# Where the decay/gate low-rank activations and lower bounds are issued in the queue-driven schedule, and how their readers wait for them

A Trainium2 kernel in Tile, reviewed for correctness before it was run.

## The reference

~~~python
import jax, jax.numpy as jnp
from jax import lax
import numpy as np
D_MODEL = 2048
BATCH = 1
SEQ = 512
DEPTH = 1
CHUNK = 64
D_RWKV = D_MODEL // 2
D_HGRN = D_MODEL - D_RWKV
RWKV_HEAD = 64
RWKV_HEADS = D_RWKV // RWKV_HEAD
DECAY_RANK = max(32, int(round(1.8 * D_RWKV ** 0.5 / 32)) * 32)
A_RANK = max(32, int(round(1.8 * D_RWKV ** 0.5 / 32)) * 32)
VRES_RANK = max(32, int(round(1.3 * D_RWKV ** 0.5 / 32)) * 32)
HGRN_EXPAND = 128
HGRN_HEADS = D_HGRN // HGRN_EXPAND
HGRN_HEAD_V = D_HGRN // HGRN_HEADS
RWKV_COLS = 4 * D_RWKV + DECAY_RANK + A_RANK
HGRN_COLS = 4 * D_HGRN
IN_COLS = RWKV_COLS + HGRN_COLS
ALPHA = (2 * DEPTH) ** 0.25
BETA = (8 * DEPTH) ** -0.25
LN_EPS = 1e-5
GN_EPS = 64e-5
RMS_EPS = 1e-5
LB_FLOOR = 1e-30
kernel_name = "rwkv7_hgrn2_parallel_deepnorm"
def _heads(t, n):
    return t.reshape(t.shape[:-1] + (-1, n))
def _layer_norm(x, w, b):
    x = x.astype(jnp.float32)
    mu = jnp.mean(x, -1, keepdims=True)
    var = jnp.mean(jnp.square(x - mu), -1, keepdims=True)
    return (x - mu) * lax.rsqrt(var + LN_EPS) * w + b
def _token_shift(y, mu):
    y_prev = jnp.pad(y, ((0, 0), (1, 0), (0, 0)))[:, :-1]
    return y + mu * (y_prev - y)
def _rwkv7_scan(r, w, k, v, a_vec, b_vec):
    Bsz, T, H, N = r.shape
    def step(S, inp):
        r_t, w_t, k_t, v_t, a_t, b_t = inp
        sa = jnp.einsum('bhij,bhj->bhi', S, a_t)
        S = S * w_t[:, :, None, :] + sa[..., None] * b_t[:, :, None, :] + v_t[..., None] * k_t[:, :, None, :]
        return S, jnp.einsum('bhij,bhj->bhi', S, r_t)
    S0 = jnp.zeros((Bsz, H, N, N), jnp.float32)
    xs = tuple(jnp.moveaxis(t, 1, 0) for t in (r, w, k, v, a_vec, b_vec))
    _, o = lax.scan(step, S0, xs)
    return jnp.moveaxis(o, 0, 1)
def _rwkv7_branch(rw, v_first, w0, w_up, a0, a_up, k_k, k_a, r_k, gn_w, gn_b, v_mix):
    r, k, v, z, wd, ad = jnp.split(
        rw, [D_RWKV, 2 * D_RWKV, 3 * D_RWKV, 4 * D_RWKV, 4 * D_RWKV + DECAY_RANK], axis=-1)
    w_raw = w0 + jnp.tanh(wd) @ w_up
    decay = jnp.exp(-jnp.exp(-jax.nn.softplus(-w_raw) - 0.5))
    a = jax.nn.sigmoid(a0 + ad @ a_up)
    if v_mix is None:
        v_first = v
    else:
        v0, v_down, v_up = v_mix
        v = v + (v_first - v) * jax.nn.sigmoid(v0 + (v @ v_down) @ v_up)
    kk = _heads(k * k_k, RWKV_HEAD)
    kk = kk / jnp.maximum(jnp.sqrt(jnp.sum(kk * kk, -1, keepdims=True)), 1e-12)
    k = k * (1.0 + (a - 1.0) * k_a)
    rh, kh, vh = _heads(r, RWKV_HEAD), _heads(k, RWKV_HEAD), _heads(v, RWKV_HEAD)
    ah = _heads(a, RWKV_HEAD)
    o = _rwkv7_scan(rh, _heads(decay, RWKV_HEAD), kh, vh, -kk, kk * ah)
    mu = jnp.mean(o, -1, keepdims=True)
    var = jnp.mean(jnp.square(o - mu), -1, keepdims=True)
    o = (o - mu) * lax.rsqrt(var + GN_EPS) * _heads(gn_w, RWKV_HEAD) + _heads(gn_b, RWKV_HEAD)
    o = o + jnp.sum(rh * kh * _heads(r_k, RWKV_HEAD), -1, keepdims=True) * vh
    return o.reshape(rw.shape[:-1] + (D_RWKV,)) * jax.nn.silu(z), v_first
def _hgrn2_chunkwise(q, log_f, k, i):
    Bsz, T, H, DK = q.shape
    DV = i.shape[-1]
    NC = T // CHUNK
    def to_chunks(t):
        return jnp.moveaxis(t.reshape(Bsz, NC, CHUNK, H, t.shape[-1]), 1, 0)
    causal = jnp.tril(jnp.ones((CHUNK, CHUNK), bool))[None, :, :, None, None]
    def step(S, inp):
        q_c, lf_c, k_c, i_c = inp
        b = jnp.cumsum(lf_c, axis=1)
        diff = b[:, :, None] - b[:, None, :]
        decay = jnp.where(causal, jnp.exp(jnp.where(causal, diff, 0.0)), 0.0)
        att = jnp.einsum('btshd,bshd->btsh', q_c[:, :, None] * decay, k_c)
        o_intra = jnp.einsum('btsh,bshv->bthv', att, i_c)
        o_inter = jnp.einsum('bthd,bhdv->bthv', q_c * jnp.exp(b), S)
        b_last = b[:, -1]
        k_dec = k_c * jnp.exp(b_last[:, None] - b)
        S = S * jnp.exp(b_last)[..., None] + jnp.einsum('bshd,bshv->bhdv', k_dec, i_c)
        return S, o_intra + o_inter
    S0 = jnp.zeros((Bsz, H, DK, DV), jnp.float32)
    _, o = lax.scan(step, S0, (to_chunks(q), to_chunks(log_f), to_chunks(k), to_chunks(i)))
    return jnp.moveaxis(o, 0, 1).reshape(Bsz, T, H, DV)
def _hgrn2_branch(hg, lb, g_norm_w):
    q, f_raw, i_in, z = jnp.split(hg, 4, axis=-1)
    q = jax.nn.silu(q)
    log_lb = jnp.log(jnp.maximum(lb, LB_FLOOR))
    log_f = jnp.logaddexp(log_lb, jnp.log1p(-lb) + jax.nn.log_sigmoid(f_raw))
    k = (1.0 - lb) * jax.nn.sigmoid(-f_raw)
    o = _hgrn2_chunkwise(_heads(q, HGRN_EXPAND), _heads(log_f, HGRN_EXPAND),
                         _heads(k, HGRN_EXPAND), _heads(i_in, HGRN_HEAD_V))
    o = o * lax.rsqrt(jnp.mean(o * o, -1, keepdims=True) + RMS_EPS)
    return o.reshape(hg.shape[:-1] + (D_HGRN,)) * g_norm_w * jax.nn.silu(z)
def setup_inputs(seed: int = 0) -> dict:
    key = jax.random.key(seed)
    ks = jax.random.split(key, 24)
    L, L1 = DEPTH, DEPTH - 1
    def nrm(k, shape, s):
        return s * jax.random.normal(k, shape, jnp.float32)
    x = nrm(ks[0], (BATCH, SEQ, D_MODEL), 1.0)
    col_scale = jnp.concatenate([
        jnp.ones((2 * D_RWKV,), jnp.float32), jnp.full((D_RWKV,), BETA, jnp.float32),
        jnp.ones((D_RWKV + DECAY_RANK + A_RANK,), jnp.float32),
        jnp.ones((2 * D_HGRN,), jnp.float32), jnp.full((D_HGRN,), BETA, jnp.float32),
        jnp.ones((D_HGRN,), jnp.float32)])
    w_in = nrm(ks[1], (L, D_MODEL, IN_COLS), D_MODEL ** -0.5) * col_scale
    shift_mu = jax.random.uniform(ks[2], (L, RWKV_COLS), jnp.float32)
    ramp = (jnp.arange(D_RWKV, dtype=jnp.float32) / (D_RWKV - 1)) ** 0.85
    w_decay0 = -6.0 + 5.0 * ramp + nrm(ks[3], (L, D_RWKV), 0.1)
    w_decay_up = nrm(ks[4], (L, DECAY_RANK, D_RWKV), 0.3 * DECAY_RANK ** -0.5)
    a0 = nrm(ks[5], (L, D_RWKV), 0.1)
    a_up = nrm(ks[6], (L, A_RANK, D_RWKV), 0.3 * A_RANK ** -0.5)
    k_k = 0.85 + nrm(ks[7], (L, D_RWKV), 0.05)
    k_a = 1.0 + nrm(ks[8], (L, D_RWKV), 0.05)
    r_k = nrm(ks[9], (L, D_RWKV), 0.1)
    ln_x_w = 1.0 + nrm(ks[10], (L, D_RWKV), 0.05)
    ln_x_b = nrm(ks[11], (L, D_RWKV), 0.02)
    v_mix0 = 1.0 + nrm(ks[12], (L1, D_RWKV), 0.1)
    v_mix_down = nrm(ks[13], (L1, D_RWKV, VRES_RANK), D_RWKV ** -0.5)
    v_mix_up = nrm(ks[14], (L1, VRES_RANK, D_RWKV), 0.3 * VRES_RANK ** -0.5)
    lb_logits = nrm(ks[15], (L, D_HGRN), 0.5)
    g_norm_w = 1.0 + nrm(ks[16], (L, D_HGRN), 0.05)
    w_out = nrm(ks[17], (L, D_MODEL, D_MODEL), BETA * D_MODEL ** -0.5)
    ln_w = 1.0 + nrm(ks[18], (L, D_MODEL), 0.05)
    ln_b = nrm(ks[19], (L, D_MODEL), 0.02)
    return {"x": x, "w_in": w_in, "shift_mu": shift_mu, "w_decay0": w_decay0,
            "w_decay_up": w_decay_up, "a0": a0, "a_up": a_up, "k_k": k_k, "k_a": k_a,
            "r_k": r_k, "ln_x_w": ln_x_w, "ln_x_b": ln_x_b, "v_mix0": v_mix0,
            "v_mix_down": v_mix_down, "v_mix_up": v_mix_up, "lb_logits": lb_logits,
            "g_norm_w": g_norm_w, "w_out": w_out, "ln_w": ln_w, "ln_b": ln_b}
def reference(x, w_in, shift_mu, w_decay0, w_decay_up, a0, a_up, k_k, k_a, r_k, ln_x_w, ln_x_b,
              v_mix0, v_mix_down, v_mix_up, lb_logits, g_norm_w, w_out, ln_w, ln_b):
    out_dtype = x.dtype
    lb_sm = jax.nn.softmax(lb_logits.astype(jnp.float32), axis=0)
    lower_bounds = jnp.cumsum(lb_sm, axis=0) - lb_sm[0]
    h = x.astype(jnp.float32)
    v_first = None
    for l in range(DEPTH):
        proj = jnp.einsum('btd,dc->btc', h, w_in[l].astype(jnp.float32))
        rw = _token_shift(proj[..., :RWKV_COLS], shift_mu[l])
        hg = proj[..., RWKV_COLS:]
        v_mix = None if l == 0 else (v_mix0[l - 1], v_mix_down[l - 1], v_mix_up[l - 1])
        o_rwkv, v_first = _rwkv7_branch(rw, v_first, w_decay0[l], w_decay_up[l], a0[l], a_up[l],
                                        k_k[l], k_a[l], r_k[l], ln_x_w[l], ln_x_b[l], v_mix)
        o_hgrn = _hgrn2_branch(hg, lower_bounds[l], g_norm_w[l])
        y = jnp.einsum('btc,cd->btd', jnp.concatenate([o_rwkv, o_hgrn], axis=-1), w_out[l])
        h = _layer_norm(ALPHA * h + y, ln_w[l], ln_b[l])
    return h.astype(out_dtype)
_drawn_inputs = setup_inputs
def setup_inputs(seed=0):
    import zlib
    import numpy as np
    out = dict(_drawn_inputs(seed))
    spreads = {}
    factors = {'w_decay_up': 8.0,
     'a0': 7.257,
     'a_up': 2.748,
     'k_k': 27.567,
     'k_a': 6.839,
     'ln_x_w': 7.21,
     'ln_x_b': 33.036,
     'g_norm_w': 5.662,
     'ln_b': 2.918}
    for name, (base, spread) in spreads.items():
        noise = np.random.default_rng([zlib.crc32(name.encode()), seed]).standard_normal(out[name].shape)
        drawn = base * np.exp(spread * noise) if base else spread * noise
        out[name] = __import__('jax').numpy.asarray(drawn.astype(out[name].dtype))
    for name, factor in factors.items():
        out[name] = (out[name] * factor).astype(out[name].dtype)
    return out
~~~

## The kernel before

This version read memory that it had not written, or went out of bounds:

~~~text
RuntimeError: Attempt to read data for sbuf tensor wa_296 (id: 55) accessed memory that's uninitialized
~~~

~~~python
import math
import concourse.bass as bass
import concourse.tile as tile
from concourse import mybir
from concourse._compat import with_exitstack
F32 = mybir.dt.float32
F32R = mybir.dt.float32r
U8 = mybir.dt.uint8
AF = mybir.ActivationFunctionType
ALU = mybir.AluOpType
AX = mybir.AxisListType
PSUM = bass.MemoryType.PSUM
P = 128
T = 512
D = 2048
KT = D // P
DR = 1024
NPAIR = 8
NHEAD = 8
C = 64
NCH = T // C
LEVELS = (1, 2, 4, 8, 16, 32, 64)
DECAY = math.exp(-0.5)
ALPHA = 2.0 ** 0.25
LN_EPS = 1e-5
GN_EPS = 64e-5
RMS_EPS = 1e-5
HALF = 1024
PC_MU, PC_W0, PC_A0, PC_KK, PC_KA, PC_RK, PC_GW, PC_GB, PC_LB, PC_HW, NPC = (
    0, 33, 41, 49, 57, 65, 73, 81, 89, 97, 105)
def _order():
    o = [("w", 0)]
    for g in range(NPAIR // 2):
        for p in (2 * g, 2 * g + 1):
            o += [("k", p), ("r", p), ("v", p)]
            if g:
                o.append(("z", p - 2))
        o += [("q", 2 * g), ("f", 2 * g), ("g", 2 * g), ("i", g)]
        o += [("q", 2 * g + 1), ("f", 2 * g + 1), ("g", 2 * g + 1)]
    return o + [("z", NPAIR - 2), ("z", NPAIR - 1)]
SETS = {AF.Sigmoid: "sigmoid", AF.Tanh: "sigmoid", AF.Exp: "exp", AF.Ln: "exp"}
class Plan:
    HOP = 0.12
    LEAD = 0.05
    SLACK = 0.6
    EARLY = 0.1
    def __init__(self, room):
        self.clock = {"pe": 0.0, "dve": 0.0, "act": 0.0, "pool": 0.0}
        self.table = None
        self.queues = []
        self.ready, self.busy = {}, {}
        self.room = room
        self.slots = {tag: [0.0] * n for tag, n in room.items()}
    def start(self, e, op):
        t = 0.0
        for r in op.reads:
            if r in self.ready:
                x, by = self.ready[r]
                t = max(t, x if by == e else x + self.HOP)
        for w in op.writes:
            x, by = self.busy.get(w, (0.0, e))
            if e != "pe" or by is None:
                t = max(t, x if by == e else x + self.HOP)
        return t
    def best(self, op):
        c = []
        for e, cost, f in op.ways:
            if op.table and op.table != self.table:
                cost += 1.3
            r = self.start(e, op)
            s = max(r, self.clock[e])
            c.append((s + cost, s, r, e, f))
        return min(c, key=lambda x: x[0])
    def issue(self, op, way=None):
        end, s, r, e, f = way or self.best(op)
        f()
        if op.table:
            self.table = op.table
        self.clock[e] = end
        for w in op.writes:
            self.ready[w] = (end, e)
            self.busy[w] = (end, e)
        for x in op.reads:
            if self.busy.get(x, (0.0, e))[0] <= end:
                self.busy[x] = (end, e)
    def queue(self):
        self.queues.append([])
        return self.queues[-1]
    def add(self, queue, gen):
        queue.append([gen, None, False])
    def free(self, tag, n=1):
        return len(self.slots[tag]) >= n
    def step(self, th):
        now = self.clock["pe"]
        gen, item, held = th
        if not held:
            item = next(gen, StopIteration)
            if item is StopIteration:
                th[0] = None
                return True
            th[1:] = item, True
        if callable(item):
            if not item():
                return False
        else:
            way = self.best(item)
            end, s, r, e, f = way
            if e == "pe":
                if r > now + self.LEAD:
                    return False
            elif s > now + self.SLACK or r > max(self.clock[e], now) + self.EARLY:
                return False
            self.issue(item, way)
        th[2] = False
        return True
    def pump(self):
        moved = False
        for q in self.queues:
            while q and self.step(q[0]):
                moved = True
                if q[0][0] is None:
                    q.pop(0)
        return moved
    def until(self, test):
        idle = 0
        while not test():
            if self.pump():
                idle = 0
            else:
                self.clock["pe"] += 0.05
                idle += 1
                if idle > 4000:
                    raise RuntimeError("no thread can go on")
    def run(self, gen):
        for item in gen:
            if callable(item):
                self.until(item)
            else:
                self.issue(item)
class Op:
    def __init__(self, ways, reads, writes, table=None):
        def key(ap):
            return getattr(ap, "tensor", ap).name
        self.ways, self.table = ways, table
        self.reads, self.writes = [key(a) for a in reads], [key(a) for a in writes]
@with_exitstack
def mixer_kernel(ctx, tc, x_t, x_r, w_all, par, up, ln_wb, consts, hmask, out):
    nc = tc.nc
    pe, sc_e, dve, pool = nc.tensor, nc.scalar, nc.vector, nc.gpsimd
    cpool = ctx.enter_context(tc.tile_pool(name="cpool", bufs=1))
    spool = ctx.enter_context(tc.tile_pool(name="spool", bufs=1))
    ppool = ctx.enter_context(tc.tile_pool(name="ppool", bufs=1, space=PSUM))
    dpool = ctx.enter_context(tc.tile_pool(name="dpool", bufs=1, space=bass.MemoryType.DRAM))
    ctx.enter_context(tc.manual_schedule())
    uid = [0]
    def nm(s):
        uid[0] += 1
        return f"{s}{uid[0]}"
    PBUFS = {"main": 4, "acc": 2, "mix": 2}
    BUFS = {"t": 16, "q4": 6, "big": 1, "inv": 2, "ia": 1, "g": 5, "wr": 3, "wh": 3, "wl": 3, "pf": 1,
            "pc": 4, "up": 1, "mv": 4, "rs": 8, "scan": 2, "sm": 2, "sq": 1, "tot": 2}
    plan = Plan({**BUFS, **PBUFS})
    tags = {}
    def st(tag, shape, dt=F32):
        return spool.tile(shape, dt, tag=tag, name=nm(tag), bufs=BUFS[tag])
    def take(tag, shape=(P, T), dt=F32):
        if not plan.free(tag):
            raise RuntimeError(f"no room: {tag}")
        at = min(plan.slots[tag])
        plan.slots[tag].remove(at)
        if tag in PBUFS:
            t = ppool.tile(list(shape), dt, tag=tag, name=nm(tag), bufs=PBUFS[tag])
        else:
            t = st(tag, list(shape), dt)
        name = t.tensor.name
        plan.busy[name] = (at, None)
        tags[name] = tag
        return t
    def drop(*tiles):
        for t in tiles:
            name = t.tensor.name
            plan.slots[tags.pop(name)].append(plan.busy[name][0])
    def room(**need):
        return lambda: all(plan.free(tag, n) for tag, n in need.items())
    def has(S, *names):
        return lambda: all(n in S for n in names)
    def landed(*tiles):
        names = [getattr(t, "tensor", t).name for t in tiles]
        def test():
            now = plan.clock["pe"] + plan.LEAD
            if not plan.free("mix") or min(plan.slots["mix"]) + plan.HOP > now:
                return False
            return all(plan.ready.get(n, (0.0, None))[0] + plan.HOP <= now for n in names)
        return test
    def size(ap):
        n = 1
        for s in ap.shape[1:]:
            n *= s
        return n
    def mm(o, l, r, start=True, stop=True, **kw):
        return Op([("pe", max(size(l), size(r), 64) / 600.0,
                    lambda: pe.matmul(o, l, r, start=start, stop=stop, **kw))], [l, r], [o])
    def tr(o, i):
        return Op([("pe", 0.22, lambda: pe.transpose(o, i, ident))], [i], [o])
    def act_way(o, i, f, scale=1.0, bias=0.0):
        cost = 0.15 + size(o) * 0.00084
        if f == AF.Copy:
            return "act", cost, lambda: sc_e.activation(o, i, f, scale=scale)
        return "act", cost, lambda: sc_e.activation(o, i, f, scale=scale, bias=bias)
    def act(o, i, f, scale=1.0, bias=0.0):
        return Op([act_way(o, i, f, scale, bias)], [i], [o], SETS.get(f))
    def dve_op(reads, o, f, n=None, per=0.00105):
        return Op([("dve", 0.08 + (n or size(o)) * per, f)], reads, [o])
    def tt(o, a, b, f=ALU.mult):
        return dve_op([a, b], o, lambda: dve.tensor_tensor(o, a, b, f))
    def ts(o, a, s1, s2, f1, f2=None):
        if f2 is None:
            return dve_op([a], o, lambda: dve.tensor_scalar(o, a, s1, None, f1), per=0.0008)
        return dve_op([a], o, lambda: dve.tensor_scalar(o, a, s1, s2, f1, f2), per=0.0008)
    def stt(o, a, s, b, f1, f2):
        return dve_op([a, b], o, lambda: dve.scalar_tensor_tensor(o, a, s, b, f1, f2))
    def red(o, i):
        return dve_op([i], o, lambda: dve.tensor_reduce(o, i, AX.X, ALU.add), size(i))
    def cpred(o, m, i):
        return dve_op([i], o, lambda: dve.copy_predicated(o, m, i))
    def dtr(o, i):
        return dve_op([i], o, lambda: dve.transpose(o, i))
    def memset(o, v):
        return Op([("pool", 0.1, lambda: pool.memset(o, v))], [], [o])
    def copy(o, i, scale=1.0):
        if scale != 1.0:
            f = lambda: dve.tensor_scalar(o, i, scale, None, ALU.mult)
        else:
            f = lambda: dve.tensor_copy(o, i)
        return Op([act_way(o, i, AF.Copy, scale), ("dve", 0.08 + size(o) * 0.00105, f)], [i], [o])
    splits = plan.queue()
    evacs = plan.queue()
    def split(hi, lo, raw):
        yield act(hi, raw, AF.Copy)
        yield tt(lo, raw, hi.bitcast(F32), ALU.subtract)
    xh = spool.tile([P, KT, T], F32R, tag="xh", name="xh", bufs=1)
    xl = spool.tile([P, KT, T], F32R, tag="xl", name="xl", bufs=1)
    raws, parts = {}, {}
    nload = w_all.shape[0]
    QT = HALF // 2
    def load(j):
        if j < nload and j not in raws:
            raws[j] = st("wr", [P, HALF])
            nc.sync.dma_start(raws[j], w_all[j])
    def ready(i, tags=("wh", "wl")):
        if i < 2 * nload and i not in parts:
            load(i // 2)
            parts[i] = tuple(st(t, [P, QT], F32R) for t in tags)
            plan.add(splits, split(*parts[i], raws[i // 2][:, i % 2 * QT : i % 2 * QT + QT]))
    def three(ps, lh, ll, rh, rl, first, last):
        n = size(rh)
        for i, (l, r) in enumerate(((lh, rh), (lh, rl), (ll, rh))):
            plan.clock["pe"] += n / 2370.0
            pe.matmul(ps, l, r, start=first and i == 0, stop=last and i == 2)
            plan.pump()
        if last:
            plan.ready[ps.tensor.name] = plan.busy[ps.tensor.name] = (plan.clock["pe"], "pe")
    def by_now(t):
        e = plan.ready.get(t.tensor.name)
        return e is not None and e[0] + plan.HOP <= plan.clock["pe"]
    def part(i, width):
        ready(i)
        hi, lo = parts[i]
        plan.until(lambda: by_now(lo))
        load(i // 2 + 1)
        load(i // 2 + 2)
        return (hi.rearrange("p (k c) -> p k c", c=width), lo.rearrange("p (k c) -> p k c", c=width))
    def main_ps():
        plan.until(lambda: plan.free("main") and min(plan.slots["main"]) + plan.HOP <= plan.clock["pe"])
        return take("main")
    def proj(u):
        ps = main_ps()
        for j in range(4):
            hi, lo = part(4 * u + j, P)
            for kk in range(4):
                if kk == 1:
                    ready(4 * u + j + 1)
                k = 4 * j + kk
                three(ps, hi[:, kk], lo[:, kk], xh[:, k], xl[:, k], k == 0, k == KT - 1)
        return ps
    def rows(q, width, lh, ll, order=range(KT), hook=None):
        pss = []
        per = QT // width
        for j in range(KT // per):
            if hook:
                hook(j)
            hi, lo = part(q + j, width)
            for t in range(4):
                if j == 0:
                    pss.append(main_ps()[:, :width])
                if t == 1:
                    ready(q + j + 1)
                sl = slice(t * P, t * P + P)
                for kk in range(per):
                    n = j * per + kk
                    k = order[n]
                    three(pss[t], lh[:, k, sl], ll[:, k, sl], hi[:, kk], lo[:, kk], n == 0, n == KT - 1)
        return pss
    nunit = [0]
    def unit(n=1):
        u = nunit[0]
        nunit[0] += n
        return u
    cst = cpool.tile([P, 4 * P + T], F32, tag="cst", name="cst")
    ident = cst[:, 0:P]
    ones_blk = cst[:, P : 2 * P]
    ones_all = cst[:, 2 * P : 3 * P]
    mask_r = cst[:, 3 * P : 4 * P]
    reset = cst[:, 4 * P : 4 * P + T]
    hm = cpool.tile([P, 64 * len(LEVELS)], U8, tag="hm", name="hm")
    pr = cpool.tile([P, NPC], F32, tag="pr", name="pr")
    om = cpool.tile([P, 33], F32, tag="om", name="om")
    oka = cpool.tile([P, 8], F32, tag="oka", name="oka")
    eps = cpool.tile([P, 3], F32, tag="eps", name="eps")
    lw = cpool.tile([P, 6, 8], F32, tag="lw", name="lw")
    olb, lbm = lw[:, 4], lw[:, 5]
    def pcol(base, p):
        return pr[:, base + p : base + p + 1]
    def load_constants():
        nc.sync.dma_start(pr, par)
        nc.sync.dma_start(cst, consts)
        raw = st("t", [P, T])
        nc.sync.dma_start(raw[:, : 64 * len(LEVELS)], hmask)
        return raw
    def constants(raw):
        yield ts(om, pr[:, PC_MU : PC_MU + 33], -1.0, 1.0, ALU.mult, ALU.add)
        yield ts(oka, pr[:, PC_KA : PC_KA + 8], -1.0, 1.0, ALU.mult, ALU.add)
        for i, e in enumerate((LN_EPS, GN_EPS, RMS_EPS)):
            yield memset(eps[:, i : i + 1], e)
        raw = raw[:, : 64 * len(LEVELS)]
        yield dve_op([raw], hm, lambda: dve.tensor_copy(hm, raw))
    def lower_bounds():
        l = pr[:, PC_LB : PC_LB + 8]
        yield tt(lw[:, 0], l, l, ALU.max)
        yield tt(lw[:, 1], l, lw[:, 0], ALU.subtract)
        yield act(lw[:, 1], lw[:, 1], AF.Exp)
        yield dve_op([lw], lw, lambda: dve.reciprocal(lw[:, 2], lw[:, 1]), 8)
        yield tt(lw[:, 2], lw[:, 2], lw[:, 1])
        yield tt(lw[:, 3], lw[:, 2], lw[:, 2], ALU.subtract)
        yield ts(lw[:, 4], lw[:, 3], -1.0, 1.0, ALU.mult, ALU.add)
        yield ts(lw[:, 5], lw[:, 3], 1e-30, None, ALU.max)
    def chunks(t):
        return t.rearrange("p (c s) -> p c s", s=C)
    RESERVE = 4
    def evac_room(n=1):
        return lambda: plan.free("t", n + RESERVE)
    def shift(ps, col, put):
        def run():
            yield evac_room()
            t = take("t")
            yield act(t, ps, AF.Identity, scale=om[:, col : col + 1])
            yield stt(t[:, 1:], ps[:, : T - 1], pcol(PC_MU, col), t[:, 1:], ALU.mult, ALU.add)
            drop(ps)
            put(t)
        plan.add(evacs, run())
    gated = [None] * KT
    SPILL = (0, 1, 2, 3, 4, 5, 8, 9, 10, 11, 12, 13)
    spill = dpool.tile([len(SPILL), P, T], F32, tag="spill", name="spill")
    def put_gated(k, g):
        gated[k] = g
        if k in SPILL:
            nc.gpsimd.dma_start(spill[SPILL.index(k)], g)
            drop(g)
    scores = {}
    def rwkv_prep(S, p):
        yield room(t=3, q4=2, up=1, pf=1)
        upw = take("up", [P, P])
        nc.sync.dma_start(upw, up[:, p * P : p * P + P])
        plan.ready[upw.tensor.name] = (plan.clock["pe"] + 2.5, "dma")
        ar = take("q4", [P, NCH, 2 * C])
        bk = take("q4", [P, NCH, 2 * C])
        a, sg, kx2 = take("t"), take("t"), take("t")
        yield landed(wa, upw)
        psw = take("mix")
        yield mm(psw, upw[0:64], wa[0:64])
        yield act(sg, psw, AF.Sigmoid, bias=pcol(PC_W0, p))
        drop(psw)
        yield landed(wa)
        psa = take("mix")
        yield mm(psa, upw[64:128], wa[64:128])
        yield act(a, psa, AF.Sigmoid, bias=pcol(PC_A0, p))
        drop(psa, upw)
        yield Op([("dve", 1.15, lambda: dve.tensor_tensor_scan(sg, reset, sg, 0.0, ALU.mult, ALU.add))],
                 [sg], [sg])
        pf = take("pf", [P, NCH, C + 1])
        yield memset(pf[:, :, 0:1], 1.0)
        yield has(S, "k")
        k = S["k"]
        yield act(kx2, k, AF.Square, scale=pcol(PC_KK, p))
        yield landed(kx2)
        pss = take("mix")
        yield mm(pss, ones_blk, kx2)
        rn = kx2
        yield ts(rn, pss, 1e-24, None, ALU.max)
        drop(pss)
        yield act(rn, rn, AF.Ln)
        yield act(rn, rn, AF.Exp, scale=-0.5)
        yield act(pf[:, :, 1:], chunks(sg), AF.Exp, scale=-DECAY)
        yield act(sg, sg, AF.Exp, scale=DECAY)
        pinv = sg
        S["pc"] = pc = take("pc", [P, NCH])
        yield stt(rn, k, pcol(PC_KK, p), rn, ALU.mult, ALU.mult)
        kap = rn
        yield copy(pc, pf[:, :, C])
        yield tt(ar[:, :, :C], chunks(kap), pf[:, :, :C])
        yield tt(kap, kap, a)
        yield tt(bk[:, :, :C], chunks(kap), chunks(pinv))
        yield ts(a, a, pcol(PC_KA, p), oka[:, p : p + 1], ALU.mult, ALU.add)
        yield tt(k, k, a)
        yield tt(bk[:, :, C:], chunks(k), chunks(pinv))
        drop(a, kap, pinv)
        o = S["ot"] = take("t")
        S["o"] = o.rearrange("p (j f) -> p j f", f=P)
        yield has(S, "r")
        r = S["r"]
        yield tt(ar[:, :, C:], chunks(r), pf[:, :, 1:])
        drop(pf)
        yield stt(r, r, pcol(PC_RK, p), k, ALU.mult, ALU.mult)
        drop(k)
        S["ar"], S["bk"] = ar, bk
        half = p % 2
        if half == 0:
            yield room(big=1)
            scores[p // 2] = take("big", [P, 32, P])
        sc = scores[p // 2]
        for c4 in range(0, NCH, 4):
            pss = []
            for h in range(2):
                hs = slice(h * 64, h * 64 + 64)
                yield landed(bk, ar)
                ps = take("mix")
                pss.append(ps)
                for c in range(c4, c4 + 4):
                    yield mm(ps[:, (c - c4) * P : (c - c4 + 1) * P], bk[hs, c], ar[hs, c])
            for h in range(2):
                i0 = half * 16 + h * NCH + c4
                yield tt(sc[:, i0 : i0 + 4], pss[h].rearrange("p (i f) -> p i f", f=P),
                         mask_r[:, None, :].to_broadcast([P, 4, P]))
                drop(pss[h])
        S["scored"] = True
        yield has(S, "v")
        yield landed(r, S["v"])
        psb = take("mix")
        yield mm(psb, ones_blk, r)
        yield tt(r, psb, S["v"])
        drop(psb)
        S["bv"] = r
    def rwkv_invert(sc):
        yield room(inv=2)
        a_i = take("inv", [64, 32, 32])
        tmp = take("inv", [64, HALF])
        for q in range(2):
            qs = slice(32 * q, 32 * q + 32)
            yield dtr(a_i[qs], sc[qs, :, qs].rearrange("p i t -> p t i"))
        yield memset(a_i.rearrange("p t s -> p (t s)")[:, ::33], 1.0)
        for i in range(1, 31):
            n = 31 - i
            w = tmp[:, : n * i].rearrange("p (t c) -> p t c", c=i)
            yield tt(w, a_i[:, i + 1 :, i, None].to_broadcast([64, n, i]),
                     a_i[:, i, None, :i].to_broadcast([64, n, i]))
            yield tt(a_i[:, i + 1 :, :i], a_i[:, i + 1 :, :i], w, ALU.add)
        t11 = tmp[0:32].rearrange("p (s i) -> p s i", i=32)
        yield dtr(t11, a_i[0:32].rearrange("p t s -> p s t"))
        for q in (1, 0):
            qs = slice(32 * q, 32 * q + 32)
            yield dtr(sc[qs, :, qs].rearrange("p i t -> p t i"), a_i[qs])
        drop(a_i)
        yt = tmp[32:64].rearrange("p (i f) -> p i f", f=32)
        for i0 in (0, 16):
            yield landed(sc, tmp)
            pt = take("mix")
            py = pt.rearrange("p (i f) -> p i f", f=32)
            for i in range(i0, i0 + 16):
                yield mm(py[32:64, i - i0], sc[0:32, i, 32:64], t11[:, :, i])
            yield copy(yt[:, i0 : i0 + 16], py[32:64])
            drop(pt)
        for i0 in (0, 16):
            yield landed(sc, tmp)
            pt = take("mix")
            px = pt.rearrange("p (i f) -> p i f", f=32)
            for i in range(i0, i0 + 16):
                yield mm(px[0:32, i - i0], yt[:, i], sc[32:64, i, 32:64])
            yield copy(sc[0:32, i0 : i0 + 16, 32:64], px[0:32])
            drop(pt)
        drop(tmp)
    hc = [slice(64 * h, 64 * h + 64) for h in range(2)]
    def rwkv_scan(S, half, sc):
        yield has(S, "v")
        yield room(scan=1)
        pc, ar, bk, v = S["pc"], S["ar"], S["bk"], S["v"]
        o_all = S["o"]
        own = take("scan", [P, 8, P])
        zs, bts, bds, rt = [own[:, i] for i in range(3)], [own[:, 3], own[:, 4]], [own[:, 5], own[:, 6]], own[0:64, 7]
        zt = {}
        def turn(c):
            if c % 2 == 0:
                yield landed(v)
                pv = take("mix")
                yield tr(pv[:, :P], v[:, c * C : (c + 2) * C])
                for j in range(2):
                    zt[c + j] = zs[(c + j) % 3]
                    yield copy(zt[c + j][64:128], pv[64 * j : 64 * j + 64, :P])
                drop(pv)
            yield landed(bk)
            pb = take("mix")
            yield tr(pb[:, :P], bk[:, c])
            yield copy(bts[c % 2], pb[:, :P])
            drop(pb)
        yield from turn(0)
        bd = None
        for c in range(NCH):
            inst = [half * 16 + h * NCH + c for h in range(2)]
            z, bt = zt[c], bts[c % 2]
            yield lambda: plan.free("acc")
            px = take("acc")
            if c > 0:
                yield mm(px[:, :P], ar[:, c], bd)
            for h in range(2):
                yield mm(px[0:64, hc[h]], sc[64:128, inst[h], 0:64], z[64:128, hc[h]],
                         start=(c == 0), skip_group_check=True)
            yield copy(rt, px[0:64, :P], scale=-1.0)
            if c < NCH - 1:
                bn = bds[c % 2]
                if c == 0:
                    yield memset(bds[0], 0.0)
                    yield memset(bds[1], 0.0)
                else:
                    yield act(bn, bd, AF.Copy, scale=pc[:, c : c + 1])
                yield from turn(c + 1)
            yield landed(rt)
            psa = take("mix")
            for h in range(2):
                yield mm(psa[0:64, hc[h]], sc[0:64, inst[h], 0:64], rt[:, hc[h]])
            yield copy(z[0:64], psa[0:64, :P])
            drop(psa)
            if c < NCH - 1:
                yield landed(z, bt)
                pd = take("mix")
                yield mm(pd[:, :P], bt, z)
            for h in range(2):
                yield mm(px[64:128, hc[h]], sc[:, inst[h], 64:128], z[:, hc[h]],
                         start=(c == 0), skip_group_check=True)
            if c < NCH - 1:
                for h in range(2):
                    yield stt(bn[hc[h], hc[h]], pd[hc[h], hc[h]], pc[hc[h], c : c + 1],
                              bn[hc[h], hc[h]], ALU.mult, ALU.add)
                drop(pd)
                bd = bn
            yield copy(o_all[64 * (c % 2) : 64 * (c % 2) + 64, c // 2], px[64:128, :P])
            drop(px)
        drop(ar, bk, own, pc, v)
    def rwkv_finish(S, p):
        o_all = S["o"]
        yield room(sm=1, sq=1)
        og = o_all.rearrange("p j (h i) -> p (j h) i", i=64)
        sm = take("sm", [P, 3, 8])
        sq = take("sq", [P, 8, 64])
        yield red(sm[:, 0], og)
        yield ts(sm[:, 0], sm[:, 0], 1.0 / 64, None, ALU.mult)
        yield tt(og, og, sm[:, 0, :, None].to_broadcast([P, 8, 64]), ALU.subtract)
        yield act(sq, og, AF.Square)
        yield red(sm[:, 1], sq)
        yield act(sm[:, 2], sm[:, 1], AF.Ln, scale=1.0 / 64, bias=eps[:, 1:2])
        yield act(sm[:, 2], sm[:, 2], AF.Exp, scale=-0.5)
        yield tt(og, og, sm[:, 2, :, None].to_broadcast([P, 8, 64]))
        drop(sm, sq)
        yield has(S, "z", "bv")
        yield room(g=1, sq=1)
        g = take("g")
        sz = take("sq")
        z = S["z"]
        yield landed(o_all)
        po = take("mix")
        for j in range(4):
            yield tr(po[:, j * P : j * P + P], o_all[:, j])
        yield act(sz, z, AF.Sigmoid)
        yield stt(g, po, pcol(PC_GW, p), S["bv"], ALU.mult, ALU.add)
        drop(po)
        yield tt(z, z, sz)
        yield stt(g, g, pcol(PC_GB, p), z, ALU.add, ALU.mult)
        drop(z, S["bv"], S["ot"], sz)
        put_gated(p, g)
    def rwkv_group(SS, grp):
        yield lambda: all("scored" in S for S in SS)
        sc = scores[grp]
        yield from rwkv_invert(sc)
        done = []
        def run(S, half):
            yield from rwkv_scan(S, half, sc)
            done.append(half)
            if len(done) == 2:
                drop(sc)
            plan.add(finishes, rwkv_finish(S, 2 * grp + half))
        for half in range(2):
            plan.add(scans[half], run(SS[half], half))
    def tiles(t):
        return t.rearrange("p (c t) -> p c t", t=P)
    def hgrn_head(S, h):
        yield has(S, "f", "q")
        yield room(t=1, q4=2, tot=2)
        q, f, k = S["q"], S["f"], S["k"]
        dt_ = take("t")
        dg = tiles(dt_)
        of = take("q4", [P, 6, P])
        qq = take("q4", [P, 4, 192])
        tots = [take("tot", [P, 256]) for _ in range(2)]
        yield copy(qq[:, :, :P], tiles(q))
        yield tt(q, q, f)
        yield copy(qq[:, :, P:], q.rearrange("p (c j two) -> p c j two", c=4, two=2)[:, :, :, 1])
        for c2 in range(2):
            yield landed(k, qq)
            pt = take("mix")
            ps = pt[:, :384].rearrange("p (c t) -> p c t", t=192)
            for c in range(2):
                cc = 2 * c2 + c
                yield mm(ps[:, c], k[:, cc * P : cc * P + P], qq[:, cc])
            d2 = dg[:, 2 * c2 : 2 * c2 + 2]
            yield tt(d2, ps[:, :, :P], ident[:, None, :].to_broadcast([P, 2, P]))
            yield cpred(d2.rearrange("p c (j two) -> p c j two", two=2)[:, :, :, 1],
                        hm[:, None, 0:64].to_broadcast([P, 2, 64]), ps[:, :, P:])
            drop(pt)
        drop(qq)
        tot = f
        for m, w in enumerate((2, 4, 8, 16, 32, 64, 128, 256)):
            hw = w // 2
            nb = T // w
            qv = q.rearrange("p (b two w) -> p b two w", two=2, w=hw)
            kv = k.rearrange("p (b two w) -> p b two w", two=2, w=hw)
            tv = tot[:, : T // hw].rearrange("p (b two) -> p b two", two=2)
            yield tt(qv[:, :, 1], qv[:, :, 1], tv[:, :, 0:1].to_broadcast([P, nb, hw]))
            yield tt(kv[:, :, 0], kv[:, :, 0], tv[:, :, 1:2].to_broadcast([P, nb, hw]))
            if w < 256:
                nt = tots[m % 2]
                yield tt(nt[:, :nb], tv[:, :, 0], tv[:, :, 1])
                tot = nt
            yield landed(q, k)
            ps = take("mix")
            if w <= 64:
                for c in range(4):
                    yield mm(ps[:, c * 64 : c * 64 + 64], k[:, c * P : c * P + P],
                             q[:, c * P : c * P + P].rearrange("p (b two w) -> p b two w", two=2, w=w)[:, :, 1])
                yield cpred(
                    dg.rearrange("p c (b two w) -> p c b two w", two=2, w=w)[:, :, :, 1],
                    hm[:, (m + 1) * 64 : (m + 2) * 64].rearrange("p (b w) -> p b w", w=w)[
                        :, None].to_broadcast([P, 4, 64 // w, w]),
                    ps[:, :256].rearrange("p (c b w) -> p c b w", c=4, w=w))
            elif w == 128:
                for j in range(2):
                    yield mm(ps[:, j * P : j * P + P], k[:, 2 * j * P : 2 * j * P + P],
                             q[:, (2 * j + 1) * P : (2 * j + 2) * P])
                yield copy(of[:, 0:6:5], ps[:, : 2 * P].rearrange("p (j t) -> p j t", t=P))
            else:
                for j in range(2):
                    yield mm(ps[:, j * 256 : j * 256 + 256], k[:, j * P : j * P + P], q[:, 256:512])
                yield copy(of[:, 1:5], tiles(ps))
            drop(ps)
        drop(k, f, *tots)
        yield has(S, "i")
        yield room(g=1)
        i_all = S["i"]
        hs = slice(h % 2 * P, h % 2 * P + P)
        yield landed(i_all, of, dg)
        po = take("mix")
        off = {(0, 1): 0, (0, 2): 1, (0, 3): 2, (1, 2): 3, (1, 3): 4, (2, 3): 5}
        for t in range(4):
            for s in range(t + 1):
                yield mm(po[:, t * P : t * P + P], i_all[:, s, hs],
                         dg[:, t] if s == t else of[:, off[(s, t)]], start=(s == 0), stop=(s == t))
        o2, g = q, take("g")
        yield act(o2, po, AF.Square)
        yield copy(g, po)
        drop(po, of, dt_)
        S["used"]()
        yield landed(o2)
        pm = take("mix")
        yield mm(pm, ones_all, o2)
        yield act(o2, pm, AF.Ln, scale=1.0 / P, bias=eps[:, 2:3])
        drop(pm)
        yield act(o2, o2, AF.Exp, scale=-0.5)
        yield tt(g, g, o2)
        drop(o2)
        yield has(S, "g")
        yield stt(g, g, pcol(PC_HW, h), S["g"], ALU.mult, ALU.mult)
        drop(S["g"])
        put_gated(8 + h, g)
    def silu(ps, put):
        def run():
            yield evac_room()
            t = take("t")
            yield act(t, ps, AF.Sigmoid)
            yield tt(t, ps, t)
            drop(ps)
            put(t)
        plan.add(evacs, run())
    def gates(ps, h, put):
        def run():
            yield evac_room(2)
            f, k = take("t"), take("t")
            yield act(f, ps, AF.Sigmoid)
            yield act(k, ps, AF.Sigmoid, scale=-1.0)
            drop(ps)
            yield ts(f, f, olb[:, h : h + 1], lbm[:, h : h + 1], ALU.mult, ALU.add)
            yield ts(k, k, olb[:, h : h + 1], None, ALU.mult)
            put(f, k)
        plan.add(evacs, run())
    scans = [plan.queue(), plan.queue()]
    groups, finishes, preps = plan.queue(), plan.queue(), plan.queue()
    heads = plan.queue()
    u0, u1 = unit(), unit()
    xraw = {}
    def load_x(k):
        xraw[k] = st("t", [P, T])
        nc.sync.dma_start(xraw[k], x_t[:, k])
    load(2 * u0)
    load_x(0)
    load(2 * u1)
    for k in range(1, 8):
        load_x(k)
    ps0, ps1 = main_ps(), main_ps()
    plan.clock["pe"] = 11.0
    for k in range(KT):
        if k == 0:
            ready(4 * u0)
            plan.run(split(xh[:, 0], xl[:, 0], xraw[0]))
            ready(4 * u1)
        else:
            plan.run(split(xh[:, k], xl[:, k], xraw[k]))
        if k % 4 == 1 and k < 12:
            ready(4 * u0 + k // 4 + 1)
            ready(4 * u1 + k // 4 + 1, ("q4", "q4"))
        plan.until(lambda: not splits)
        if k == 1:
            load(2 * u0 + 1)
            for kk in range(8, 12):
                load_x(kk)
            load(2 * u1 + 1)
            for kk in range(12, KT):
                load_x(kk)
        if k == 8:
            load(2 * u1 + 2)
        if k == 13:
            ready(4 * u1 + 4)
        for ps, u in ((ps0, u0), (ps1, u1)):
            hi, lo = (a.rearrange("p (k c) -> p k c", c=P) for a in parts[4 * u + k // 4])
            three(ps, hi[:, k % 4], lo[:, k % 4], xh[:, k], xl[:, k], k == 0, k == KT - 1)
        if k == 2:
            plan.run(constants(load_constants()))
    wa = cpool.tile([P, T], F32, tag="wa", name="wa")
    def put_wa(t):
        def run():
            yield copy(wa[64:128], t[64:128])
            yield act(wa[0:64], t[0:64], AF.Tanh)
            drop(t)
            yield from lower_bounds()
        plan.add(preps, run())
    shift(ps0, 32, put_wa)
    col0 = {"r": 0, "k": 8, "v": 16, "z": 24}
    SS = [{} for p in range(NPAIR)]
    HS = [{} for _ in range(NHEAD)]
    for name, j in _order()[1:]:
        if name == "i":
            pss = rows(4 * unit(2), 2 * P, xh, xl)
            def run(pss=pss, j=j):
                yield room(ia=1)
                ia = take("ia", [P, 4, 2 * P])
                for t in range(4):
                    yield copy(ia[:, t], pss[t])
                    drop(pss[t])
                left = [2]
                def used():
                    left[0] -= 1
                    if left[0] == 0:
                        drop(ia)
                for S in HS[2 * j : 2 * j + 2]:
                    S.update(i=ia, used=used)
            plan.add(evacs, run())
            continue
        if name == "k":
            plan.add(preps, rwkv_prep(SS[j], j))
            if j % 2 == 1:
                plan.add(groups, rwkv_group(SS[j - 1 : j + 1], j // 2))
        if name == "q":
            plan.add(heads, hgrn_head(HS[j], j))
        ps = ps1 if (name, j) == ("k", 0) else proj(unit())
        if name in col0:
            shift(ps, col0[name] + j, lambda t, S=SS[j], n=name: S.__setitem__(n, t))
        elif name == "f":
            gates(ps, j, lambda f, k, S=HS[j]: S.update(f=f, k=k))
        else:
            silu(ps, lambda t, S=HS[j], n=name: S.__setitem__(n, t))
    gh = spool.tile([P, KT, T], F32R, tag="xh", name="gh", bufs=1)
    gl = spool.tile([P, KT, T], F32R, tag="xl", name="gl", bufs=1)
    korder = list(range(6)) + list(range(8, 14)) + [14, 6, 15, 7]
    whole = []
    def reload(k):
        if k in SPILL:
            plan.until(lambda: gated[k] is not None and plan.free("t", 1))
            gated[k] = take("t")
            nc.sync.dma_start(gated[k], spill[SPILL.index(k)])
            plan.ready[gated[k].tensor.name] = (plan.clock["pe"] + 3.0, "dma")
    for k in korder[:4]:
        reload(k)
    def hook(j):
        while len(whole) < min(j + 2, KT):
            n = len(whole)
            if n + 4 < KT:
                reload(korder[n + 4])
            k = korder[n]
            plan.until(lambda: gated[k] is not None)
            plan.run(split(gh[:, k], gl[:, k], gated[k]))
            drop(gated[k])
            whole.append(k)
    stats = cpool.tile([P, 4, 5, 6], F32, tag="stats", name="stats")
    ys = [[None] * 4 for _ in range(4)]
    yt = []
    lnw = None
    blocks = [(0, 512), (512, 512), (1024, 512), (1536, 256), (1792, 256)]
    def row_out(t, b, ps, xr, last=True):
        c0, n = blocks[b]
        d = c0 // T
        if c0 % T == 0:
            ys[t][d] = yt[4 * t + d]
        y = ys[t][d][:, c0 % T : c0 % T + n]
        def run():
            yield stt(y, xr, ALPHA, ps, ALU.mult, ALU.add)
            drop(ps)
            if last:
                drop(xr)
            yield Op([("dve", 0.6, lambda: dve.bn_stats(stats[:, t, b], y))], [y], [stats])
            yield tt(y, y, lnw[:, 0, c0 : c0 + n])
        plan.add(evacs, run())
    def residual(t, c0, n):
        xr = take("g")
        nc.sync.dma_start(xr, x_r[t, :, c0 : c0 + n])
        plan.ready[xr.tensor.name] = (plan.clock["pe"] + 3.0, "dma")
        return xr
    for b, (c0, n) in enumerate(blocks[:3]):
        pss = rows(4 * unit(4), T, gh, gl, korder, hook if b == 0 else None)
        if b == 0:
            plan.until(lambda: not any(plan.queues))
            for t in range(8):
                y2 = take("q4" if t < 6 else "inv", [P, 2, T])
                yt += [y2[:, 0], y2[:, 1]]
            lnw = take("big", [P, 2, D])
            nc.sync.dma_start(lnw, ln_wb[None].to_broadcast([P, 2, D]))
        for t in range(4):
            plan.until(room(g=1))
            row_out(t, b, pss[t], residual(t, c0, n))
    pss = rows(4 * unit(2), 256, gh, gl, korder)
    last = 4 * unit(2)
    xr2 = []
    for t in range(4):
        plan.until(room(g=1))
        xr2.append(residual(t, 1536, 512))
    prs = []
    for j in range(8):
        ready(last + j, ("wh", "wl") if j < 2 else ("t", "t"))
        prs.append(part(last + j, 256))
    for t in range(4):
        row_out(t, 3, pss[t], xr2[t][:, :256], False)
    for t in range(4):
        sl = slice(t * P, t * P + P)
        ps = main_ps()[:, :256]
        for n, k in enumerate(korder):
            hi, lo = prs[n // 2]
            three(ps, gh[:, k, sl], gl[:, k, sl], hi[:, n % 2], lo[:, n % 2], n == 0, n == KT - 1)
        row_out(t, 4, ps, xr2[t][:, 256:])
        def finish(t=t):
            mv, rs, mean = take("mv", [P, 2]), take("rs", [P, 1]), take("rs", [P, 1])
            yield Op([("dve", 0.1, lambda: dve.bn_aggr(mv, stats[:, t]))], [stats], [mv])
            yield act(rs, mv[:, 1:2], AF.Ln, bias=eps[:, 0:1])
            yield act(rs, rs, AF.Exp, scale=-0.5)
            yield ts(mean, mv[:, 0:1], -1.0, None, ALU.mult)
            for d in range(4):
                y = ys[t][d]
                ds_ = slice(d * T, d * T + T)
                yield stt(y, lnw[:, 0, ds_], mean, y, ALU.mult, ALU.add)
                yield stt(y, y, rs, lnw[:, 1, ds_], ALU.mult, ALU.add)
                (nc.sync if d % 2 == 0 else nc.scalar).dma_start(out[t * P : t * P + P, ds_], y)
        plan.add(evacs, finish())
    plan.until(lambda: not evacs)
def _layout(inputs):
    import numpy as np
    f = {k: np.asarray(v) for k, v in inputs.items()}
    x = f["x"][0]
    x_t = np.ascontiguousarray(x.T.reshape(KT, P, T).transpose(1, 0, 2))
    x_r = np.ascontiguousarray(x.reshape(4, P, D))
    w, wo = f["w_in"][0], f["w_out"][0]
    hg = 4 * DR + P
    units = []
    def cols(m, c0, n, per):
        a = m[:, c0 : c0 + n].reshape(KT // per, per, P, n).transpose(0, 2, 1, 3)
        units.append(a.reshape(KT // per, P, per * n))
    first = {"w": 4 * DR, "r": 0, "k": DR, "v": 2 * DR, "z": 3 * DR,
             "q": hg, "f": hg + DR, "i": hg + 2 * DR, "g": hg + 3 * DR}
    for name, j in _order():
        n = 2 * P if name == "i" else P
        cols(w, first[name] + j * n, n, HALF // n)
    k_order = list(range(6)) + list(range(8, 14)) + [14, 6, 15, 7]
    wo = wo.reshape(KT, P, D)[k_order].reshape(D, D)
    for d in range(3):
        cols(wo, d * T, T, 2)
    for d in (1536, 1792):
        cols(wo, d, 256, 4)
    w_all = np.concatenate(units, 0)
    def ch(a):
        return a.reshape(-1, P).T
    par = np.concatenate(
        [ch(f["shift_mu"][0])]
        + [ch(f[n][0]) for n in ("w_decay0", "a0", "k_k", "k_a", "r_k", "ln_x_w", "ln_x_b",
                                 "lb_logits", "g_norm_w")], 1)
    up = np.concatenate([f["w_decay_up"][0], f["a_up"][0]], 0)
    ln_wb = np.stack([f["ln_w"][0], f["ln_b"][0]], 0)
    e = np.arange(P)
    ident = np.eye(P, dtype=np.float32)
    blk = e[:, None] // 64 == e[None, :] // 64
    s, t = e[:, None] % 64, e[None, :] % 64
    strict = (s < t).astype(np.float32)
    m = np.where(e[None, :] < 64, np.where(e[:, None] < 64, -strict, strict), (s <= t))
    reset = np.tile(np.arange(T) % C != 0, (P, 1))
    consts = np.concatenate([ident, blk, np.ones((P, P)), m, reset], 1).astype(np.float32)
    hm = []
    for b in LEVELS:
        odd = e.reshape(-1, 2, b)[:, 1].reshape(-1)
        hm.append((e[:, None] // b == odd[None, :] // b - 1).astype(np.float32))
    hm = np.concatenate(hm, 1)
    arrs = dict(x_t=x_t, x_r=x_r, w_all=w_all, par=par, up=up, ln_wb=ln_wb, consts=consts, hmask=hm)
    return {k: np.ascontiguousarray(v) for k, v in arrs.items()}
def kernel(**inputs):
    import numpy as np
    import concourse.bacc as bacc
    from concourse.bass_utils import run_bass_kernel_spmd
    arrays = _layout(inputs)
    nc = bacc.Bacc("TRN2", target_bir_lowering=False, num_devices=1)
    args = [
        nc.dram_tensor(n, a.shape, mybir.dt.from_np(a.dtype), kind="ExternalInput").ap()
        for n, a in arrays.items()
    ]
    out = nc.dram_tensor("out", (T, D), F32, kind="ExternalOutput").ap()
    with tile.TileContext(nc) as tc:
        mixer_kernel(tc, *args, out)
    r = run_bass_kernel_spmd(nc, [arrays], core_ids=[0])
    return np.asarray(r.results[0]["out"]).reshape(1, T, D)
~~~

## The change

The change makes the first RWKV preparation wait until the shared tile `wa` has been written. The evacuation that fills `wa` and computes the lower bounds moves from the `preps` queue to the `evacs` queue, and a flag in `W` tells every preparation that `wa` exists. `landed` goes back to a strict lookup, so a tile that no operation has written can no longer count as ready.

~~~diff
--- before.py
+++ after.py
@@ -189,9 +189,9 @@
         def test():
             now = plan.clock["pe"] + plan.LEAD
             if not plan.free("mix") or min(plan.slots["mix"]) + plan.HOP > now:
                 return False
-            return all(plan.ready.get(n, (0.0, None))[0] + plan.HOP <= now for n in names)
+            return all(plan.ready[n][0] + plan.HOP <= now for n in names)
         return test
     def size(ap):
         n = 1
         for s in ap.shape[1:]:
@@ -374,8 +374,9 @@
         plan.ready[upw.tensor.name] = (plan.clock["pe"] + 2.5, "dma")
         ar = take("q4", [P, NCH, 2 * C])
         bk = take("q4", [P, NCH, 2 * C])
         a, sg, kx2 = take("t"), take("t"), take("t")
+        yield has(W, "wa")
         yield landed(wa, upw)
         psw = take("mix")
         yield mm(psw, upw[0:64], wa[0:64])
         yield act(sg, psw, AF.Sigmoid, bias=pcol(PC_W0, p))
@@ -750,15 +751,17 @@
             three(ps, hi[:, k % 4], lo[:, k % 4], xh[:, k], xl[:, k], k == 0, k == KT - 1)
         if k == 2:
             plan.run(constants(load_constants()))
     wa = cpool.tile([P, T], F32, tag="wa", name="wa")
+    W = {}
     def put_wa(t):
         def run():
             yield copy(wa[64:128], t[64:128])
             yield act(wa[0:64], t[0:64], AF.Tanh)
             drop(t)
+            W["wa"] = True
             yield from lower_bounds()
-        plan.add(preps, run())
+        plan.add(evacs, run())
     shift(ps0, 32, put_wa)
     col0 = {"r": 0, "k": 8, "v": 16, "z": 24}
     SS = [{} for p in range(NPAIR)]
     HS = [{} for _ in range(NHEAD)]
~~~

## The check

The check is the build for the chip, then a run in the instruction-level simulator with its race detector on. The run must end, and the outputs must be finite and agree with the reference within bounds. The ways it can end:

A. it passes
B. a data race: two accesses to the same memory (SBUF, PSUM or DRAM) that nothing orders, a PSUM bank conflict among them
C. a semaphore race: a wait that different increments can meet, or an increment or clear that is not ordered with a wait and can change what the wait sees
D. deadlock or hang: instructions wait on each other for ever, whether the build finds the cycle, the simulator stops, or the run times out
E. NaN or inf turns up in an output or on the way
F. wrong values: finite, but they differ from the reference by more than the check allows
G. a read of memory that was never written or still holds another tile's data, or an access out of bounds
H. the build refuses the kernel: no space, an operand or instruction that the hardware rules do not allow, or a check of the builder such as low-precision accumulation
I. the chip stops the program with an error

## The review, before the run

**Order of `wa`.** `shift(ps0, 32, put_wa)` puts its thread on `evacs`. The loop then adds `rwkv_prep(SS[0], 0)` to `preps` and the shift of `ps1` to `evacs`, all before the next pump. When the first shift ends, `put` runs inside its last step, so `evacs` holds the ended thread, the k0 shift and the new `put_wa` thread. Appending to the list being stepped is safe: `pump` pops index 0, which is still the ended thread.

In the old code the new thread landed behind `rwkv_prep(0)` on `preps`, which explains the reported read. Now `W["wa"] = True` executes only after `copy(wa[64:128], ...)` and `act(wa[0:64], ..., AF.Tanh)` have been issued. `yield has(W, "wa")` stands before the first matmul on `wa`. The two writes cover all 128 partitions, and both halves are read.

**Closures.** `W` and `wa` are bound before any pump that can start `rwkv_prep`. Safe.

**Strict `plan.ready[n]`.** A missing name would raise KeyError at build, so each call was checked.
- `wa` is written before its flag; `upw` gets an explicit entry.
- `kx2`, `bk`, `ar`, `r` and `v` are written by ops issued earlier in the thread or before `has`.
- `sc` and `tmp` are written by the score multiplies and the inversion.
- `rt`, `z` and `bt` share the name of `own`; `o_all` is written by the scan.
- `q`, `k`, `qq`, `of`, `dg`, `i_all` and `o2` are all written before their waits.

**`lw`.** `lower_bounds` now runs in `evacs` ahead of the first `gates` thread, which reads `olb` and `lbm` as scalars. FIFO order closes it. With depth 1 the bound is 0, so `lw[:, 4]` is 1 and `lw[:, 5]` is 1e-30, matching the reference.

**Queue deadlock.** The moved thread takes no slot and waits for no room; it frees one `t`. `rwkv_prep(0)` may hold three `t`, two `q4` and `up` while it waits. With two shifted tiles that makes five of 16 `t`, so `evac_room` (five free) still holds. `wa` and k0 do not depend on `preps`. Later, prep 2 may hold the last two `q4`, but both scans of group 0 can finish and return four.

**Start-up slots.** Seventeen raw tiles pass through 16 `t` slots; the last reuses one whose split is already issued. Parts 5 to 7 fill all six `q4`, and their matmuls are issued before any preparation starts. Loads 3 and 4 of `wr` reuse slots whose splits are done. None of this changed.

**PSUM.** Four `main`, two `acc` and two `mix` make eight banks. In `px`, for c > 0 the matmul from `bd` starts the whole region and the head matmuls accumulate. At c = 0 both heads start on disjoint columns and nothing accumulates afterwards, which the Trainium skill's page "PSUM — Partial Sum Buffer" allows, since a start clears bits and not data.

**Uninitialised reads elsewhere.** `of` is filled by `0:6:5` and `1:5`. `dg` starts as a full product with `ident`. Both `bds` are cleared at c = 0. `stats` gets all five blocks before `finish`. `zs` rotates over three buffers, so `turn(c + 1)` never overwrites the current `z`.

**Numerics.** `pinv` is at most exp(0.6065 × 64), about 7e16, and masked entries stay finite. The forward substitution reads `a_i[:, i + 1 :, i]` before any later step alters it. The hierarchical HGRN products never divide. `hm` levels 1 to 64 match w = 1 to 64; 128 and 256 go through `off` correctly.

**Least trust.** Everything after the first read of `wa` was not reached by the previous run, so a fault in scan, inversion or tail could still appear. The `RESERVE` accounting under a slightly different modelled timeline comes next. No concrete failure was found in either.

A 0.75, B 0.04, C 0.01, D 0.04, E 0.02, F 0.07, G 0.03, H 0.03, I 0.01

Forecast: A

## The result

The version passed the check.

## Why

**The earlier try decides the main point.** The version before stopped with "Attempt to read data for sbuf tensor wa_296 (id: 55) accessed memory that's uninitialized". In code order, `rwkv_prep(SS[0], 0)` goes on `preps` before any pump runs the shift of `ps0`. Only when that shift ends does `put_wa` add its thread. With `plan.add(preps, run())` the writer therefore stood behind its reader in a FIFO queue.

The reader was let through because `plan.ready.get(n, (0.0, None))` gave a tile that nothing had written the time zero. Its matmul on `wa[0:64]` was then issued with no earlier write for Tile to order it after.

**Writer before reader.** `W["wa"] = True` runs after the copy to `wa[64:128]` and the Tanh to `wa[0:64]` have been issued. `yield has(W, "wa")` stands before the first matmul on `wa`. The writes now precede the reads in program order, and Tile supplies the semaphores from there. The flag also covers both halves, whereas `plan.ready` keeps one entry per tile name and appears after the first write.

**The new queue.** `evacs` is not blocked by `preps` here. The `put_wa` thread takes no slot. While the first preparation waits it holds three `t`; with the shifted tiles of `ps0`, k0, r0 and v0, the most that can stand ahead of `put_wa`, that is at most seven of 16, so `evac_room()` still finds the five free slots it needs.

**`lw` before `gates`.** Four `main` slots force this order. `ps0`, `ps1`, r0 and v0 can fill them, so k1 needs a drop. The first shift runs `drop(ps)` and `put(t)` in the same step. The `put_wa` thread is therefore on `evacs` before k1 is projected, and so before the first `gates` thread is added. FIFO order then puts `lower_bounds()` ahead of the reads of `olb` and `lbm`.

**Strict lookup.** `plan.ready[n]` raises KeyError for a name no operation has written. The build finished, so no `landed` test that was reached met such a name.

**Small slips that would have broken it (not run).**
- The flag without the move: the head of `preps` waits for a thread behind it. The writer can never run, and `until` would in the end raise "no thread can go on".
- The move without the flag: a preparation that reached `landed(wa, upw)` before the first write to `wa` would meet KeyError with the strict lookup. With the lenient one it would depend on the modelled times.
- The flag set before the Tanh: a preparation could issue its matmul while half of `wa` had no write in program order.

**The rest of the kernel.** The scan, inversion, HGRN levels and output tail are unchanged. The pass shows that they build, run without a reported race and agree with the reference within the bounds of the check.

**Not settled.** No run shown here has only one of the three edits, so their separate need rests on reading the code. The numerical margin is not shown. The earlier error names the tile but not the instruction that read it.

## On a chip

The skill page "ScalarE: Activation LUTs" gives up to 165 ULP of error for `exp` measured on trn2 over inputs in [1,2), and this kernel leans on chains of `Ln` and `Exp`; whether the simulator errs in the same way, and how much margin the bounds leave, is not shown. The costs in `Plan` choose the issue order and, for `copy`, the engine, all at build, so by the code a chip that runs at other speeds should change the time and not the order of accesses that depend on each other.

## The review in hindsight

The forecast was right. The step that decided it was placing the threads in code order: `rwkv_prep(SS[0], 0)` enters `preps` before any pump, `put_wa` arrives later, and the move to `evacs` together with `has(W, "wa")` puts the writes first. The check that appending to `evacs` inside its own step is safe belonged to the same argument, as did the walk over every `landed` call for a possible KeyError.

One step was thinner than it looked: "FIFO order closes it" for `lw`. FIFO only helps if the `put_wa` thread is already queued when the first `gates` thread is added. The thread is created late, at the end of the first shift. What closes the gap is the count of four `main` slots, which forces `drop(ps)` and so `put(t)` before k1 can be projected. The conclusion was right, but that count was left out.

## What to carry to other kernels

When a schedule is built from FIFO queues, place each writer and its readers in queue order, including threads that are added by other threads. A reader at the head of a queue must not depend on a thread behind it in the same queue. A readiness test should not treat a tile that was never written as ready at time zero; here that default let a read be issued before any write. When a writer moves to another queue, recheck what else rides in the same thread, and count the slots that force its place.
